# Loading of the small per-channel parameters through one PE transpose, with retimed deferred work and retimed mLSTM head interleaving

A Trainium2 kernel in Tile, reviewed for correctness before it was run.

## The reference

~~~python
import math
import jax, jax.numpy as jnp
from jax import lax
import numpy as np
D_MODEL = 2048
BATCH = 1
SEQ = 512
DEPTH = 1
H_A = 8
DQK_A = 128
DV_A = 256
D_A = H_A * DV_A
QK_A = H_A * DQK_A
CHUNK = 64
CONV_K = 4
H_B = 16
D_NOPE = 128
D_ROPE = 64
D_HQK = D_NOPE + D_ROPE
D_VB = 128
D_B = H_B * D_VB
Q_LORA = 512
KV_LORA = 512
Q_BLOCK = 128
ROPE_THETA = 10000.0
EPS = 1e-6
NEG_INF = -1e30
SPLIT_SIZES = (QK_A, QK_A, D_A, D_A, H_A, H_A, D_A, Q_LORA, KV_LORA, D_ROPE, D_B, D_MODEL, D_MODEL)
N_IN = sum(SPLIT_SIZES)
kernel_name = "hybrid_mlstm_mla_gated_block"
def rms_norm(x, g):
    x32 = x.astype(jnp.float32)
    y = x32 * lax.rsqrt(jnp.mean(x32 * x32, axis=-1, keepdims=True) + EPS)
    return (y * g.astype(jnp.float32)).astype(x.dtype)
def causal_depthwise_conv(x, w):
    s_len = x.shape[1]
    xp = jnp.pad(x, ((0, 0), (CONV_K - 1, 0), (0, 0)))
    out = xp[:, CONV_K - 1:] * w[CONV_K - 1]
    for j in range(CONV_K - 1):
        out = out + xp[:, j:j + s_len] * w[j]
    return out
def rope_tables(positions):
    inv_freq = jnp.exp(-math.log(ROPE_THETA) * jnp.arange(0, D_ROPE, 2, dtype=jnp.float32) / D_ROPE)
    ang = positions.astype(jnp.float32)[..., None] * inv_freq
    return jnp.cos(ang)[:, :, None, :], jnp.sin(ang)[:, :, None, :]
def apply_rope(x, cos, sin):
    x32 = x.astype(jnp.float32)
    x1, x2 = jnp.split(x32, 2, axis=-1)
    return jnp.concatenate([x1 * cos - x2 * sin, x2 * cos + x1 * sin], axis=-1).astype(x.dtype)
def mlstm_chunkwise(q, k, v, i_pre, f_pre):
    b_sz, s_len, n_h, dk = q.shape
    dv = v.shape[-1]
    n_chunks = s_len // CHUNK
    f32 = jnp.float32
    def chunks(t):
        t = t.astype(f32).reshape((b_sz, n_chunks, CHUNK, n_h) + t.shape[3:])
        return jnp.moveaxis(t, (1, 3), (0, 2))
    qc_all = chunks(q) * (dk ** -0.5)
    kc_all = chunks(k)
    vc_all = chunks(v)
    ic_all = chunks(i_pre)
    lf_all = jax.nn.log_sigmoid(chunks(f_pre))
    causal = jnp.tril(jnp.ones((CHUNK, CHUNK), dtype=bool))
    def step(carry, xs):
        c_st, n_st, m_st = carry
        qc, kc, vc, ic, fc = xs
        b = jnp.cumsum(fc, axis=-1)
        g = b[..., -1]
        d = jnp.where(causal, b[..., :, None] - b[..., None, :] + ic[..., None, :], NEG_INF)
        inter = b + m_st[..., None]
        m_i = jnp.maximum(jnp.max(d, axis=-1), inter)
        s = jnp.einsum('bhid,bhjd->bhij', qc, kc) * jnp.exp(d - m_i[..., None])
        decay = jnp.exp(inter - m_i)
        num = jnp.einsum('bhij,bhje->bhie', s, vc) + decay[..., None] * jnp.einsum('bhid,bhde->bhie', qc, c_st)
        den = jnp.sum(s, axis=-1) + decay * jnp.einsum('bhid,bhd->bhi', qc, n_st)
        h = num / jnp.maximum(jnp.abs(den), jnp.exp(-m_i))[..., None]
        w = g[..., None] - b + ic
        m_new = jnp.maximum(g + m_st, jnp.max(w, axis=-1))
        carry_scale = jnp.exp(g + m_st - m_new)
        kw = kc * jnp.exp(w - m_new[..., None])[..., None]
        c_new = carry_scale[..., None, None] * c_st + jnp.einsum('bhjd,bhje->bhde', kw, vc)
        n_new = carry_scale[..., None] * n_st + jnp.sum(kw, axis=-2)
        return (c_new, n_new, m_new), h
    init = (jnp.zeros((b_sz, n_h, dk, dv), f32), jnp.zeros((b_sz, n_h, dk), f32), jnp.zeros((b_sz, n_h), f32))
    _, h_all = lax.scan(step, init, (qc_all, kc_all, vc_all, ic_all, lf_all))
    h_all = jnp.moveaxis(h_all, (0, 2), (1, 3)).reshape(b_sz, s_len, n_h, dv)
    return h_all.astype(v.dtype)
def causal_attention(q, k, v):
    b_sz, s_len, n_h, dq = q.shape
    n_blocks = s_len // Q_BLOCK
    scale = dq ** -0.5
    key_idx = jnp.arange(s_len)
    q_blocks = jnp.moveaxis(q.reshape(b_sz, n_blocks, Q_BLOCK, n_h, dq), 1, 0)
    def one_block(args):
        q_blk, blk_id = args
        q_idx = blk_id * Q_BLOCK + jnp.arange(Q_BLOCK)
        s = jnp.einsum('bqhd,bkhd->bhqk', q_blk, k).astype(jnp.float32) * scale
        s = jnp.where(key_idx[None, :] <= q_idx[:, None], s, NEG_INF)
        p = jax.nn.softmax(s, axis=-1).astype(v.dtype)
        return jnp.einsum('bhqk,bkhd->bqhd', p, v)
    o = lax.map(one_block, (q_blocks, jnp.arange(n_blocks)))
    return jnp.moveaxis(o, 0, 1).reshape(b_sz, s_len, n_h, v.shape[-1])
def hybrid_layer(x, cos, sin, norm_g, w_in, gate_bias, conv_w, mlstm_norm_g, w_a,
                 q_lat_g, kv_lat_g, w_uq, w_ukv, q_norm_g, k_norm_g, w_b, w_out):
    b_sz, s_len, _ = x.shape
    h = rms_norm(x, norm_g)
    proj = jnp.einsum('bsd,dn->bsn', h, w_in)
    offsets = [int(o) for o in np.cumsum(SPLIT_SIZES)[:-1]]
    (q_a, k_a, v_a, o_a, i_a, f_a, z_a, c_q, c_kv, k_r, z_b, g_a, g_b) = jnp.split(proj, offsets, axis=-1)
    qk_a = jax.nn.silu(causal_depthwise_conv(jnp.concatenate([q_a, k_a], axis=-1), conv_w))
    q_a, k_a = jnp.split(qk_a, 2, axis=-1)
    h_a = mlstm_chunkwise(q_a.reshape(b_sz, s_len, H_A, DQK_A),
                          k_a.reshape(b_sz, s_len, H_A, DQK_A),
                          v_a.reshape(b_sz, s_len, H_A, DV_A),
                          i_a + gate_bias[:H_A], f_a + gate_bias[H_A:])
    h_a = rms_norm(h_a, mlstm_norm_g.reshape(H_A, DV_A)).reshape(b_sz, s_len, D_A)
    y_a = jnp.einsum('bsc,cd->bsd', jax.nn.sigmoid(o_a) * h_a * jax.nn.silu(z_a), w_a)
    q_b = jnp.einsum('bsr,rn->bsn', rms_norm(c_q, q_lat_g), w_uq).reshape(b_sz, s_len, H_B, D_HQK)
    kv_b = jnp.einsum('bsr,rn->bsn', rms_norm(c_kv, kv_lat_g), w_ukv).reshape(b_sz, s_len, H_B, D_NOPE + D_VB)
    k_nope, v_b = jnp.split(kv_b, [D_NOPE], axis=-1)
    k_b = jnp.concatenate([k_nope, jnp.broadcast_to(k_r[:, :, None, :], (b_sz, s_len, H_B, D_ROPE))], axis=-1)
    q_b = rms_norm(q_b, q_norm_g)
    k_b = rms_norm(k_b, k_norm_g)
    q_b = jnp.concatenate([q_b[..., :D_NOPE], apply_rope(q_b[..., D_NOPE:], cos, sin)], axis=-1)
    k_b = jnp.concatenate([k_b[..., :D_NOPE], apply_rope(k_b[..., D_NOPE:], cos, sin)], axis=-1)
    o_b = causal_attention(q_b, k_b, v_b).reshape(b_sz, s_len, D_B)
    y_b = jnp.einsum('bsc,cd->bsd', o_b * jax.nn.silu(z_b), w_b)
    y = jax.nn.sigmoid(g_a) * y_a + jax.nn.sigmoid(g_b) * y_b
    return x + jnp.einsum('bsd,de->bse', y, w_out)
def setup_inputs(seed: int = 0) -> dict:
    key = jax.random.key(seed)
    ks = jax.random.split(key, 16)
    f32 = jnp.float32
    def nrm(k, shape, scale):
        return jax.random.normal(k, shape, f32) * scale
    x = nrm(ks[0], (BATCH, SEQ, D_MODEL), 1.0)
    positions = (jax.random.randint(ks[1], (BATCH, 1), 0, 1024, dtype=jnp.int32)
                 + jnp.arange(SEQ, dtype=jnp.int32)[None, :])
    norm_g = 1.0 + nrm(ks[2], (DEPTH, D_MODEL), 0.02)
    w_in = nrm(ks[3], (DEPTH, D_MODEL, N_IN), D_MODEL ** -0.5)
    kb1, kb2 = jax.random.split(ks[4])
    gate_bias = jnp.concatenate([nrm(kb1, (DEPTH, H_A), 0.1),
                                 jnp.linspace(3.0, 6.0, H_A, dtype=f32)[None, :] + nrm(kb2, (DEPTH, H_A), 0.1)], axis=-1)
    conv_w = nrm(ks[5], (DEPTH, CONV_K, 2 * QK_A), CONV_K ** -0.5)
    mlstm_norm_g = 1.0 + nrm(ks[6], (DEPTH, D_A), 0.02)
    w_a = nrm(ks[7], (DEPTH, D_A, D_MODEL), D_A ** -0.5)
    q_lat_g = 1.0 + nrm(ks[8], (DEPTH, Q_LORA), 0.02)
    kv_lat_g = 1.0 + nrm(ks[9], (DEPTH, KV_LORA), 0.02)
    w_uq = nrm(ks[10], (DEPTH, Q_LORA, H_B * D_HQK), Q_LORA ** -0.5)
    w_ukv = nrm(ks[11], (DEPTH, KV_LORA, H_B * (D_NOPE + D_VB)), KV_LORA ** -0.5)
    q_norm_g = 1.0 + nrm(ks[12], (DEPTH, D_HQK), 0.02)
    k_norm_g = 1.0 + nrm(ks[13], (DEPTH, D_HQK), 0.02)
    w_b = nrm(ks[14], (DEPTH, D_B, D_MODEL), D_B ** -0.5)
    w_out = nrm(ks[15], (DEPTH, D_MODEL, D_MODEL), D_MODEL ** -0.5)
    return {"x": x, "positions": positions, "norm_g": norm_g, "w_in": w_in, "gate_bias": gate_bias,
            "conv_w": conv_w, "mlstm_norm_g": mlstm_norm_g, "w_a": w_a, "q_lat_g": q_lat_g,
            "kv_lat_g": kv_lat_g, "w_uq": w_uq, "w_ukv": w_ukv, "q_norm_g": q_norm_g,
            "k_norm_g": k_norm_g, "w_b": w_b, "w_out": w_out}
def reference(x, positions, norm_g, w_in, gate_bias, conv_w, mlstm_norm_g, w_a, q_lat_g,
              kv_lat_g, w_uq, w_ukv, q_norm_g, k_norm_g, w_b, w_out):
    cos, sin = rope_tables(positions)
    for l in range(DEPTH):
        x = hybrid_layer(x, cos, sin, norm_g[l], w_in[l], gate_bias[l], conv_w[l], mlstm_norm_g[l],
                         w_a[l], q_lat_g[l], kv_lat_g[l], w_uq[l], w_ukv[l], q_norm_g[l],
                         k_norm_g[l], w_b[l], w_out[l])
    return x
_drawn_inputs = setup_inputs
def setup_inputs(seed=0):
    import zlib
    import numpy as np
    out = dict(_drawn_inputs(seed))
    spreads = {}
    factors = {'norm_g': 7.557,
     'mlstm_norm_g': 8.0,
     'q_lat_g': 8.0,
     'kv_lat_g': 8.0,
     'q_norm_g': 8.0,
     'k_norm_g': 8.0}
    for name, (base, spread) in spreads.items():
        noise = np.random.default_rng([zlib.crc32(name.encode()), seed]).standard_normal(out[name].shape)
        drawn = base * np.exp(spread * noise) if base else spread * noise
        out[name] = __import__('jax').numpy.asarray(drawn.astype(out[name].dtype))
    for name, factor in factors.items():
        out[name] = (out[name] * factor).astype(out[name].dtype)
    return out
~~~

## The kernel before

This version passed the check below.

Parts that the change does not touch are left out, as marked.

~~~python
import math
from contextlib import ExitStack
from itertools import chain, islice
import numpy as np
import concourse.bass as bass
import concourse.tile as tile
from concourse import mybir
from concourse._compat import with_exitstack
F32 = mybir.dt.float32
F32R = mybir.dt.float32r
BF16 = mybir.dt.bfloat16
I32 = mybir.dt.int32
AF = mybir.ActivationFunctionType
ALU = mybir.AluOpType
AX = mybir.AxisListType
P = 128
S = 512
T = S // P
D = 2048
KD = D // P
EPS = 1e-6
MASKED = -1e30
H_A, DK_A, DV_A = 8, 128, 256
H_B, DN, DR, DVB = 16, 128, 64, 128
DHQ = DN + DR
LORA = 512
KL = LORA // P
OFF_QA, OFF_KA, OFF_VA, OFF_OA, OFF_IF, OFF_ZA = 0, 1024, 2048, 4096, 6144, 6160
OFF_C, OFF_ZB, OFF_GA, OFF_GB = 8208, 9296, 11344, 13392
NB_RAW, NB_W, NB_L, NB_A, NB_B, NB_HEAD, NB_T, NB_ACC, NB_AUX = 4, 3, 2, 15, 12, 17, 6, 5, 3
NB_X, NB_RING, NB_HI, NB_LO = 5, 8, 3, 2
KEYS_AHEAD, ATTN_STEP, LAST_STEP, MLSTM_STEP, OUT_AHEAD, G_AHEAD = 8000, 8830, (6570, 3500), 3400, 6000, 6
EARLY = {"lat", "c", "gz", "vh", "vl", "rope", "rk"}
@with_exitstack
def hybrid_kernel(
    ctx: ExitStack,
    tc: tile.TileContext,
    x, positions, norm_g, w_in, gate_bias, conv_w, mlstm_norm_g, w_a,
    q_lat_g, kv_lat_g, w_uq, w_ukv, q_norm_g, k_norm_g, w_b, w_out,
    ident_c, tri_c, mask_c, freq_c,
    out,
):
    nc = tc.nc
    V, A, G, PE, SP = nc.vector, nc.scalar, nc.gpsimd, nc.tensor, nc.sync
    cst = ctx.enter_context(tc.tile_pool(name="cst", bufs=1))
    sp = ctx.enter_context(tc.tile_pool(name="sp", bufs=4))
    tp = ctx.enter_context(tc.tile_pool(name="tp", bufs=NB_T))
    pa = ctx.enter_context(tc.tile_pool(name="pa", bufs=NB_ACC, space=bass.MemoryType.PSUM))
    pb = ctx.enter_context(tc.tile_pool(name="pb", bufs=NB_AUX, space=bass.MemoryType.PSUM))
    dp = ctx.enter_context(tc.tile_pool(name="dp", bufs=1, space=bass.MemoryType.DRAM))
    cst.tile([P, 168], F32, tag="pad", name="pad")
    pools = {}
    def open_pool(name, side="left"):
        guard = tc.tile_pool(name=name, bufs=1, side=side, reuse_waits="tile")
        pools[name] = (guard, guard.__enter__())
        return pools[name][1]
    def close_pool(name):
        pools.pop(name)[0].__exit__(None, None, None)
    uid = [0]
    def nm(s):
        uid[0] += 1
        return f"{s}_{uid[0]}"
    def const(shape, dt, name):
        return cst.tile(shape, dt, tag=name, name=name)
    big_pool = []
    def big(shape, dt, name):
        p, n = big_pool[name in EARLY and len(big_pool) > 1]
        return p.tile(shape, dt, tag="big", name=nm(name), bufs=n)
    def tmp(n, name, dt=F32):
        return tp.tile([P, 516], dt, tag="tmp", name=nm(name))[:, :n]
    def small(shape, name, bufs=None):
        return sp.tile(shape, F32, tag=name, name=nm(name), bufs=bufs)
    def acc():
        return pa.tile([P, 512], F32, tag="acc", name=nm("acc"))
    def aux():
        return pb.tile([P, 512], F32, tag="aux", name=nm("aux"))
    def f32(ap):
        return ap.bitcast(F32)
    def split(dst_hi, dst_lo, src):
        hi = A.copy(dst_hi, src)
        lo = V.tensor_tensor(dst_lo, src, f32(dst_hi), ALU.subtract)
        return hi, lo
# ... lines 83 to 85 left out
    def mm3(ps, lh, ll, rh, rl, start, stop):
        PE.matmul(ps, lh, rh, start=start, stop=False)
        PE.matmul(ps, lh, rl, start=False, stop=False)
        PE.matmul(ps, ll, rh, start=False, stop=stop)
    def rsqrt(dst, a, n):
        y = small([P, n], "rs_y")
# ... lines 92 to 109 left out
    def load_w(src, col, width, kn, first=0):
        per = max(1, 512 // width)
        hi = lo = None
        for i in range(kn):
            k = (i + first) % kn
            if k % per == 0:
                wp = wpool[0]
                raw = wp.tile([P, per, width], F32, tag="raw", name=nm("raw"), bufs=NB_RAW)
                loads[0] = SP.dma_start(
                    raw,
                    src[k * P:(k + per) * P, col:col + width].rearrange("(r p) c -> p r c", p=P),
                )
                hi = wp.tile([P, per, width], F32R, tag="whi", name=nm("whi"), bufs=NB_W)
                lo = wp.tile([P, per, width], F32R, tag="wlo", name=nm("wlo"), bufs=NB_L)
# ... lines 124 to 128 left out
            yield hi[:, k % per, :], lo[:, k % per, :]
    later = []
    def run_later():
        if later:
            later.pop(0)()
    def proj_tok(weights, width, lhs, kn, evac):
        ps = [acc() for _ in range(T)]
        for k, (wh, wl) in enumerate(weights):
            lh, ll = lhs(k)
            for t in range(T):
# ... lines 139 to 146 left out
    def proj_ch(weights, nsub, rhs, kn, evac):
        ps = [acc() for _ in range(nsub)]
        for k, (wh, wl) in enumerate(weights):
            rh, rl = rhs(k)
            for s in range(nsub):
# ... lines 152 to 162 left out
    balance = [0]
    def weave(main, filler):
        for want in main:
            balance[0] += want
            while balance[0] > 0:
                got = next(filler, None)
                if got is None:
                    balance[0] = 0
# ... lines 171 to 177 left out
    def load_x(k):
        x_in[k] = tmp(512, "xr").rearrange("p (t c) -> p t c", t=T)
        SP.dma_start(x_in[k], x[0, :, k * P:(k + 1) * P].rearrange("(t p) c -> p t c", p=P))
    load_x(0)
    ident = const([P, P], F32, "ident")
    SP.dma_start(ident, ident_c)
    ng = const([P, KD], F32, "ng")
    SP.dma_start(ng, norm_g.rearrange("o (k p) -> p (o k)", p=P))
    hT = {}
    ssx = const([P, KD, T], F32, "ssx")
    junk = const([P, 512], BF16, "junk")
    H8 = KD // 2
    hN, a11, sh, sl, whole = {}, [], [], [], {}
    def make_h(k):
        xr = x_in.pop(k)
        ps = aux()
        for t in range(T):
            PE.transpose(ps[:, t * P:(t + 1) * P], xr[:, t, :], ident)
        hi = hp.tile([P, S], F32R, tag=f"hh{k}", name=nm("hh"))
        lo = hp.tile([P, S], F32R, tag=f"hl{k}", name=nm("hl"))
# ... lines 198 to 200 left out
        if half == 0:
            whole[j] = sap.tile([P, 2, S], F32, tag=f"sh{j}", name=nm("hn"))
# ... lines 203 to 205 left out
    def get_h(k):
        if k + 2 < KD and k + 2 not in hT:
            load_x(k + 2)
        if k + 1 < KD and k + 1 not in hT:
            make_h(k + 1)
        return hT[k]
    load_x(1)
    make_h(0)
    wg_raw = const([P, KD, 16], F32, "wg_raw")
    cq_d = [dp.tile([P, 2, 512], F32, tag=f"cq{i}", name=f"cq{i}") for i in range(2)]
    ckv_d = [dp.tile([P, 2, 512], F32, tag=f"ckv{i}", name=f"ckv{i}") for i in range(2)]
# ... lines 217 to 219 left out
    def evac_c(g):
        def evac(t, ps):
            q, kv = cq_d[t // 2][:, t % 2, :], ckv_d[t // 2][:, t % 2, :]
            cc = tmp(368, "cc")
            copy = A.copy(cc, ps)
            if g == 2:
                copies.append(copy)
            if g == 0:
                A.dma_start(q[:, 0:368], cc)
# ... lines 229 to 235 left out
    def load_c(col, gates):
        wp, n = wpool[0], 352 if gates else 368
        for k in range(KD):
            raw = wp.tile([P, 384], F32, tag="raw", name=nm("raw"), bufs=NB_RAW - 1)
            loads[0] = SP.dma_start(raw[:, :n], w_in[k * P:(k + 1) * P, col:col + n])
            hi = wp.tile([P, 384], F32R, tag="whi", name=nm("whi"), bufs=NB_W)
            lo = wp.tile([P, 384], F32R, tag="wlo", name=nm("wlo"), bufs=NB_L)
# ... lines 243 to 245 left out
            yield hi[:, :368], lo[:, :368]
    drain(proj_tok(load_c(OFF_C, False), 368, get_h, KD, evac_c(0)))
    mhalf = const([P, 32], F32, "mhalf")
    G.memset(mhalf, -0.5)
# ... lines 250 to 256 left out
    rB = const([P, S], F32, "rB")
    def spread_r():
        ps = aux()
        for t in range(T):
            dg = tmp(P, "diag")
            V.tensor_scalar(dg, ident, r[:, t:t + 1], None, ALU.mult)
            PE.matmul(ps[:, t * P:(t + 1) * P], ones, dg, start=True, stop=True)
        A.copy(rB, ps)
    htop_d = [dp.tile([P, 2, S], F32, tag=f"ht{k}", name=f"ht{k}") for k in range(H8)]
    def build(j):
# ... lines 267 to 270 left out
        def parts():
            a = sap.tile([P, 2, 256], F32R, tag=f"a11_{j}", name=nm("a11"))
            b = tmp(512, "a21", F32R).rearrange("p (a c) -> p a c", a=2)
            for dst, n in ((a, 0), (b, 256)):
                split(dst[:, 0, :], dst[:, 1, :], f[:, 0, n:n + 256])
                spills.append((htop_d[j][:, :, n:n + 256], f32(dst)))
            hi = h8p.tile([P, S], F32R, tag=f"h8h{j}", name=nm("h8h"))
            lo = h8p.tile([P, S], F32R, tag=f"h8l{j}", name=nm("h8l"))
            split(hi, lo, f[:, 1, :])
            a11.append(a)
            hN[H8 + j] = (hi, lo)
        def combine():
            a, b = tmp(512, "s12"), tmp(512, "s34")
            s1, s2, s3, s4 = a[:, 0:256], a[:, 256:512], b[:, 0:256], b[:, 256:512]
            V.tensor_tensor(s1, f[:, 0, 256:512], f[:, 1, 256:512], ALU.add)
            V.tensor_tensor(s3, f[:, 0, 0:256], f[:, 0, 256:512], ALU.subtract)
            V.tensor_tensor(s2, s1, f[:, 0, 0:256], ALU.subtract)
            V.tensor_tensor(s4, f[:, 1, 0:256], s2, ALU.subtract)
            sums.extend((a, b))
        def split_sums():
            for spill in spills:
                SP.dma_start(*spill)
            hi = sap.tile([P, 4, 256], F32R, tag=f"sh{j}", name=nm("sh"))
            lo = sap.tile([P, 4, 256], F32R, tag=f"sl{j}", name=nm("sl"))
            for n, src in enumerate(sums):
                src = src.rearrange("p (a c) -> p a c", a=2)
                split(hi[:, 2 * n:2 * n + 2, :], lo[:, 2 * n:2 * n + 2, :], src)
            sh.append(hi)
            sl.append(lo)
        return normal, parts, combine, split_sums
    later.extend((lambda: None, lambda: None, spread_r))
    for j in range(H8):
        later.extend(build(j))
    mask_f = const([P, P], F32, "mask_f")
    tri = const([P, P], F32, "tri")
    qlg = const([P, KL], F32, "qlg")
    kvlg = const([P, KL], F32, "kvlg")
    gqn = const([P, 1], F32, "gqn")
    gkn = const([P, 1], F32, "gkn")
    gqr = const([P, DR], F32, "gqr")
    gkr = const([P, DR], F32, "gkr")
    gbias = const([P, 16], F32, "gbias")
    freq = const([P, 32], F32, "freq")
    pos_i = const([P, T], I32, "pos_i")
    cw = const([P, KD, 4], F32, "cw")
    mgh = const([P, KD], F32, "mgh")
    small_loads = [
        (wg_raw, w_in[:, OFF_IF:OFF_IF + 16].rearrange("(k p) c -> p k c", p=P)),
        (qlg, q_lat_g.rearrange("o (k p) -> p (o k)", p=P)),
        (kvlg, kv_lat_g.rearrange("o (k p) -> p (o k)", p=P)),
        (freq, freq_c[0:1, :].broadcast_to([P, 32])),
        (pos_i, positions.rearrange("o (t p) -> p (o t)", p=P)),
        (gqr, q_norm_g[0:1, DN:DHQ].broadcast_to([P, DR])),
        (gkr, k_norm_g[0:1, DN:DHQ].broadcast_to([P, DR])),
        (gbias, gate_bias[0:1, :].broadcast_to([P, 16])),
        (tri, tri_c),
        (mask_f, mask_c),
        (gqn, q_norm_g[:, 0:DN].rearrange("o p -> p o")),
        (gkn, k_norm_g[:, 0:DN].rearrange("o p -> p o")),
        (mgh, mlstm_norm_g.rearrange("o (k p) -> p (o k)", p=P)),
    ] + [(cw[:, :, j], conv_w[0, j, :].rearrange("(k p) -> p k", p=P)) for j in range(4)]
    for _ in proj_tok(load_c(OFF_C + 368, False), 368, get_h, KD, evac_c(1)):
        with tc.issue_after(loads[0].ins):
            for _ in range(2):
                if small_loads:
                    SP.dma_start(*small_loads.pop(0))
    G.tensor_scalar(mgh, mgh, 0.5, None, ALU.mult)
    latT = [[], []]
    def latent(i, src, gain):
        c = [big([P, 2, 512], F32, "c") for _ in range(2)]
        for n in range(2):
            SP.dma_start(c[n], src[n])
        yield
        for k in range(KL):
            ps = aux()
            for t in range(T):
                PE.transpose(ps[:, t * P:(t + 1) * P], c[t // 2][:, t % 2, k * P:(k + 1) * P], ident)
            lt = big([P, 2, S], F32R, "lat")
            split_scaled(lt[:, 0, :], lt[:, 1, :], ps, gain[:, k:k + 1])
            latT[i].append((lt[:, 0, :], lt[:, 1, :]))
            yield 2000
    drain(proj_tok(load_c(OFF_C + 736, True), 368, get_h, KD, evac_c(2)))
    close_pool("wpc")
    close_pool("hp")
    v_d = [[dp.tile([P, T, 512], F32, tag=f"v{n}{i}", name=f"v{n}{i}") for n in "hl"] for i in range(4)]
    o_d, z_d, ga_g, gb_g = [
        [dp.tile([P, T, 512], F32, tag=f"{n}{i}", name=f"{n}{i}") for i in range(4)] for n in ("od", "zd", "gga", "ggb")]
    def tanh_out(dst):
        def done(t, src, inner):
            o = src if inner else tmp(512, "ot")
            A.activation(o, src, AF.Tanh, scale=0.5)
            A.dma_start(dst[:, t, :], o)
        return done
    def silu_out(dst):
        def done(t, src, inner):
            o = tmp(512, "ot")
            A.activation(o, src, AF.Tanh, scale=0.5)
            V.scalar_tensor_tensor(o, o, 1.0, src, ALU.add, ALU.mult)
            A.dma_start(dst[:, t, :], o)
        return done
    def silu_out_ch(dst):
        def done(t, src, inner):
            o = tmp(512, "ot")
            A.activation(o, src, AF.Tanh, scale=0.5)
            V.scalar_tensor_tensor(o, o, 1.0, src, ALU.add, ALU.mult)
# ... lines 376 to 378 left out
    def split_out(dst):
        def done(t, src, inner):
            hi, lo = tmp(512, "oh", F32R), tmp(512, "ol", F32R)
            split(hi, lo, src)
            A.dma_start(dst[0][:, t, :], f32(hi))
            A.dma_start(dst[1][:, t, :], f32(lo))
        return done
    def strassen(jobs, comb):
        count = [0]
        def load(src, row, col, ring):
            if ring:
                q = count[0] % NB_RING
                count[0] += 1
                raw = st["rra" if q < NB_RING - 1 else "rrb"].tile([P, 2, 512], F32, tag=f"rr{q}", name=nm("rr"))
            else:
                raw = st["rx"].tile([P, 2, 512], F32, tag="rx", name=nm("rx"), bufs=NB_X)
            SP.dma_start(raw, src[row:row + 256, col:col + 512].rearrange("(r p) c -> p r c", p=P))
            return raw
        half = H8 * P
# ... lines 398 to 417 left out
        def part(c, p, j):
            w = c["ring"][1 if p in (3, 4) else 2, j] if p in (3, 4, 5) else c["x"][j]
            hi = st["wh"].tile([P, 2, 512], F32R, tag="sthi", name=nm("wh"), bufs=NB_HI)
            lo = st["wl"].tile([P, 2, 512], F32R, tag="stlo", name=nm("wl"), bufs=NB_LO)
            marks[:] = split(hi, lo, w)
            c["w"] = c.get("w", []) + [(hi, lo)]
        def mult(c, p, j):
            ps = c["ps"]
            if j == 0:
# ... lines 427 to 430 left out
                elif p in (2, 6):
                    ps["b"] = [aux(), aux()]
                elif p == 4:
                    ps["d"] = [acc(), aux()]
            out = ps["acbcdab"[p]]
            hi, lo = c["w"].pop(0)
            for n in range(2):
                k = 2 * j + n
                lh, ll = comb(p, k)
                for i in range(4 if c["ch"] else 0):
                    o, ch = out[i // 2][:, (i % 2) * 256:(i % 2 + 1) * 256], slice(i * P, (i + 1) * P)
                    first = k == 0 and p not in (3, 5) and i % 2 == 0
                    PE.matmul(o, hi[:, n, ch], lh, start=first, stop=False, skip_group_check=True)
                    PE.matmul(o, hi[:, n, ch], ll, start=False, stop=False, skip_group_check=True)
                    PE.matmul(o, lo[:, n, ch], lh, start=False, stop=k == H8 - 1, skip_group_check=True)
                for i in range(0 if c["ch"] else 2):
                    tok = slice(i * P, (i + 1) * P)
                    first = k == 0 and p not in (3, 5)
                    cont = p in (3, 5)
                    PE.matmul(out[i], lh[:, tok], hi[:, n, :], start=first, stop=False, skip_group_check=cont)
                    PE.matmul(out[i], lh[:, tok], lo[:, n, :], start=False, stop=False, skip_group_check=cont)
                    PE.matmul(out[i], ll[:, tok], hi[:, n, :], start=False, stop=k == H8 - 1, skip_group_check=cont)
        def finish(c, p):
            ps, outs = c["ps"], c["outs"]
            def keep(name, src):
                c[name] = st["s15"].tile([P, 2, 512], F32, tag=name, name=nm(name))
                later.extend(lambda i=i: A.copy(c[name][:, i, :], src[i]) for i in range(2))
            def summed(i, t, n, a, b, op):
                o = tmp(512, "co")
                V.tensor_tensor(o, a, b, op)
                outs[n](t, o, True)
# ... lines 462 to 465 left out
            elif p in (2, 4):
                u, src = c["s1"], ps["b" if p == 2 else "d"]
                later.extend(lambda i=i: V.tensor_tensor(u[:, i, :], src[i], u[:, i, :], ALU.add) for i in range(2))
                if p == 4:
                    later.extend(lambda i=i: summed(i, 2 + i, 1, c["s5"][:, i, :], u[:, i, :], ALU.add) for i in range(2))
            elif p == 3:
                later.extend(lambda i=i: summed(i, i, 1, ps["c"][i], c["s1"][:, i, :], ALU.add) for i in range(2))
            elif p == 5:
                later.extend(lambda i=i: outs[0](i, ps["a"][i], False) for i in range(2))
            else:
                later.extend(lambda i=i: summed(i, 2 + i, 0, c["s1"][:, i, :], ps["b"][i], ALU.subtract) for i in range(2))
        steps = []
        for src, col, outs, ch in jobs:
# ... lines 479 to 483 left out
        for i in copies:
            tc.add_manual_dep(i.ins, marks[0].ins.name, in_turn, reason="first weights before the copies")
        for n, s in enumerate(steps):
            if n + 2 < len(steps):
                prep(*steps[n + 2])
# ... lines 489 to 505 left out
    STP = ("rra", "rx", "wl", "wh", "rrb", "s15")
    st = {n: open_pool(n, "right") for n in STP}
    jobs = []
    gz_d = [dp.tile([P, 2, S], F32, tag=f"gz{p}", name=f"gz{p}") for p in range(8)]
# ... lines 510 to 519 left out
    def rope_setup():
# ... lines 521 to 528 left out
        MAGIC = 12582912.0
# ... lines 530 to 545 left out
        SC = [2.7557319e-06, -1.9841270e-04, 8.3333333e-03, -1.6666667e-01]
        CC = [-2.7557319e-07, 2.4801587e-05, -1.3888889e-03, 4.1666667e-02, -0.5]
# ... lines 548 to 662 left out
    for k in range(H8):
        ht = htp.tile([P, 2, S], F32R, tag=f"ht{k}", name=nm("ht"))
# ... lines 665 to 670 left out
    gb_d = [dp.tile([P, 2, S], F32, tag=f"gb{p}", name=f"gb{p}") for p in range(8)]
    ga_d = [dp.tile([P, 2, S], F32, tag=f"ga{p}", name=f"ga{p}") for p in range(8)]
# ... lines 673 to 714 left out
    qk_d = [dp.tile([P, 2, S], F32, tag=f"qk{h}", name=f"qk{h}") for h in range(H_A)]
# ... lines 716 to 749 left out
    def scores(c, u, i):
# ... lines 751 to 756 left out
        PE.matmul(ps[:, :n], qst[:, u, ib], krh[:, u, :n], start=False, stop=False)
        PE.matmul(ps[:, :n], qst[:, u, ib], krl[:, u, :n], start=False, stop=True)
        V.tensor_tensor(ps[:, ib], ps[:, ib], mask_f, ALU.add)
        n = (i + 1) * P
# ... lines 761 to 763 left out
        V.tensor_tensor(nmx, nmx, sc, ALU.mult)
        pr = h[i] = tmp(512, "pr")
        l = small([P, 1], "l")
        A.activation(pr[:, :n], ps[:, :n], AF.Exp, bias=nmx, scale=sc, accum_out=l)
        V.reciprocal(l, l)
        V.tensor_scalar(pr[:, :n], pr[:, :n], l, None, ALU.mult)
    def probs_t(c, u, i):
# ... lines 771 to 776 left out
        pt_a, pt_b = h["pa"], h["pb"]
        pr = h.pop(i)
        ps = aux()
        for j in range(i + 1):
            PE.transpose(ps[:, j * P:(j + 1) * P], pr[:, j * P:(j + 1) * P], ident)
        pv = ps.rearrange("p (j i) -> p j i", i=P)
        na = min(2, i + 1)
# ... lines 784 to 788 left out
    def values(p, c, u):
        pt_a, pt_b = c[u]["pa"], c[u]["pb"]
        po = aux()
        for j in range(T):
            if j < 2:
# ... lines 794 to 798 left out
            mm3(po[:, s0:], c["vh"][:, j, u, :], c["vl"][:, j, u, :], rh, rl, j == 0, j == T - 1)
        go = tmp(512, "go")
        V.tensor_tensor(go, po, c["gz"][:, u, :], ALU.mult)
        SP.dma_start(gb_d[p][:, u, :], go)
    def pair_attn(p, c, ask):
        for u in range(2):
            c[u] = dict(
                qnT=transposed(lambda t: c["qn"][:, t, u, :], gqn[:, 0:1], "qnT"),
                knT=transposed(lambda t: c["kn"][:, t, u, :], gkn[:, 0:1], "knT"),
            )
            if u == 0:
                rope_operands(c)
        yield KEYS_AHEAD
        for step in ("S00 S01", "X00 S02", "X01 S03", "X02 S10", "X03 S11", "O0 X10 S12", "X11 S13", "X12", "X13", "O1"):
            for w in step.split():
# ... lines 814 to 824 left out
    G.memset(f32(pick), 0.0)
    G.tensor_copy(pick[0:8, :], ident[0:8, 0:8])
    G.tensor_copy(pick[32:40, :], ident[32:40, 32:40])
    emm = const([P, T, 8], F32, "emm")
    ab = const([P, T, T, 8], F32, "ab")
    def mlstm_gates():
# ... lines 831 to 850 left out
        yield 6000
        lfT = tmp(512, "lfT")[:8, :]
        iT = tmp(512, "iT")[:8, :]
        mT = tmp(512, "mT")[:8, :]
        ps = aux()
        ps2 = aux()
        for t in range(T):
            PE.transpose(ps[:8, t * P:(t + 1) * P], lf[:, t, :], ident)
            PE.transpose(ps2[:8, t * P:(t + 1) * P], gt[:, t, 0:8], ident)
        V.tensor_copy(lfT, ps[:8, :])
        V.tensor_copy(iT, ps2[:8, :])
        yield 3000
        V.tensor_tensor_scan(mT, lfT, iT, 0.0, ALU.add, ALU.max)
        ps = aux()
        for t in range(T):
            PE.matmul(ps[:8, t * P:(t + 1) * P], lf[:, t, :], tri, start=True, stop=True)
        V.tensor_tensor(iT, mT, ps[:8, :], ALU.subtract)
        split(nT[0:8, :], nT[32:40, :], iT)
        yield 4000
        ps = aux()
        lff = lf.rearrange("p t h -> p (t h)")
        PE.matmul(ps[:, 0:32], tri, lff, start=True, stop=True)
        PE.matmul(ps[:, 32:64], ones, lff, start=True, stop=True)
        for t in range(T):
            PE.transpose(ps[:, 64 + 8 * t:72 + 8 * t], mT[:, t * P:(t + 1) * P], ident[:8, :8])
        gs = const([P, T, 8], F32, "gs")
        V.tensor_copy(gs.rearrange("p t h -> p (t h)"), ps[:, 32:64])
# ... lines 878 to 882 left out
    def reload(src, pool, dst, limit):
        g = []
        def fetch():
            p, n = divmod(len(g), 2)
            g.append(pool.tile([P, 2, S], F32R, tag="g", name=nm("g"), bufs=16))
            SP.dma_start(f32(g[-1][:, 1, :]), src[p][:, n, :])
        for _ in range(G_AHEAD):
            fetch()
        yield
        for k in range(KD):
            while len(g) < min(k + 1 + G_AHEAD, limit[0]):
                fetch()
            with behind_weights(True):
# ... lines 896 to 898 left out
    def lazily(g, rest):
        def get(k):
            while k + 1 >= len(g) and len(g) < KD:
                next(rest)
            return g[k]
        return get
    u_t = []
    def out_b(d):
# ... lines 907 to 909 left out
        for k, want in enumerate(proj_tok(load_w(w_b, d * 512, 512, KD), 512, get_gb, KD, evac)):
            if k == (13 if d == 0 else 8):
                u_t.append(pools["up"][1].tile([P, T, 512], F32, tag=f"u{d}", name=f"u{d}"))
                SP.dma_start(u_t[d], gb_g[d])
            yield want
    def head_conv(h, c):
        xs, parts = [], []
        for n in range(2):
            xp = tmp(516, "xp")
            G.memset(xp[:, 0:3], 0.0)
            SP.dma_start(xp[:, 3:515], qk_d[h][:, n, :])
            xs.append(xp)
        def conv(n):
            xp, k = xs[n], 8 * n + h
            b = tmp(512, "cv")
            def taps(j0, j1):
                for j in range(j0, j1):
                    V.scalar_tensor_tensor(b, xp[:, j:j + S], cw[:, k, j:j + 1], b, ALU.mult, ALU.add)
            with behind_weights():
                V.tensor_scalar(b, xp[:, 3:515], cw[:, k, 3:4], None, ALU.mult)
                taps(0, 1)
            yield
            taps(1, 3)
            th = xp[:, 0:512]
            A.activation(th, b, AF.Tanh, scale=0.5)
            yield
            V.scalar_tensor_tensor(b, th, 1.0, b, ALU.add, ALU.mult)
            yield
            o = big([P, 2, S], F32R, "qkT")
            c["kT" if n else "qT"] = o
            A.copy(o[:, 0, :], b)
            yield
            V.tensor_tensor(o[:, 1, :], b, f32(o[:, 0, :]), ALU.subtract)
            yield
        q, k = conv(0), conv(1)
        for turn in ((), (), (q,), (q, k), (q, k), (q, k), (q, k), (k,)):
            for part in turn:
                next(part)
            yield
    hs = [dict() for _ in range(H_A)]
    cs = [dict() for _ in range(8)]
    blocks = [block_qk(n) for n in range(8)]
    weave(chain(*lats), blocks[0])
    drain(blocks[0])
    drain(pair_proj(0, cs[0]))
    weave(mlstm_gates(), blocks[1])
    drain(islice(blocks[1], 4))
    del blocks[0]
    begun = [True]
    balance[0] = 0
    def ahead(only_begun=False):
        while blocks and (begun or not only_begun):
            begun[:] = [True]
            for want in blocks[0]:
                yield want
            del blocks[0], begun[:]
    for p in range(6):
        first = chain(ahead(True), pair_proj(p + 1, cs[p + 1]))
        weave(pair_attn(p, cs[p], ATTN_STEP), chain(first, ahead()))
        drain(first)
        cs[p] = None
    drain(ahead())
    close_pool("htp")
    close_pool("h8p")
    gp = open_pool("gp", "right")
    gB, ready = [], [12]
    rest = reload(gb_d, gp, gB, ready)
    next(rest)
    get_gb = lazily(gB, rest)
    filler = chain(*(out_b(d) for d in range(4)))
    balance[0] = 0
    first = pair_proj(7, cs[7])
    weave(pair_attn(6, cs[6], LAST_STEP[0]), chain(first, islice(filler, 5)))
    drain(first)
    cs[6] = None
    ready[0] = 14
    start = head_conv(0, hs[0])
    def with_start():
        for n, want in enumerate(islice(filler, 7)):
            if n < 5:
                next(start)
            yield want
    balance[0] = 0
    weave(pair_attn(7, cs[7], LAST_STEP[1]), with_start())
    ready[0] = KD
    close_pool("bpb")
    close_pool("bpa")
    big_pool[:] = [(open_pool("bph"), NB_HEAD)]
    open_pool("up", "right")
    def head_load(h, c):
        cols = slice((h % 2) * 256, (h % 2 + 1) * 256)
        vh = c["vh"] = big([P, T, 288], F32R, "vh")
        G.memset(f32(vh[:, :, 256:257]), 1.0)
        G.memset(f32(vh[:, :, 257:258]), 0.0)
        SP.dma_start(f32(vh[:, :, 0:256]), v_d[h // 2][0][:, :, cols])
        yield
        vl = c["vl"] = big([P, T, 288], F32R, "vl")
        G.memset(f32(vl[:, :, 256:258]), 0.0)
        SP.dma_start(f32(vl[:, :, 0:256]), v_d[h // 2][1][:, :, cols])
        yield
        to = big([P, T, 256], F32, "to")
        SP.dma_start(to, o_d[h // 2][:, :, cols])
        yield
        og = c["og"] = big([P, T, 256], F32, "og")
        SP.dma_start(og, z_d[h // 2][:, :, cols])
        yield
        yield
        yield
        with behind_weights():
            V.scalar_tensor_tensor(og, to, 1.0, og, ALU.add, ALU.mult)
    def head_masks(h, c):
        pn = aux()
        PE.matmul(pn, pick[:, h:h + 1].broadcast_to([P, P]), nT, start=True, stop=True)
        wd_a = big([P, 2, S], F32, "wda")
        wd_b = big([P, 2, 256], F32, "wdb")
# ... lines 1025 to 1035 left out
    def head_mlstm(h, c):
# ... lines 1037 to 1044 left out
        for j in range(T):
            wd, sh, sl = dst(j)
            ps = aux()
            jb = slice(j * P, (j + 1) * P)
            i0 = min(j * P, 256)
            mm3(ps[:, i0:], kT[:, 0, jb], kT[:, 1, jb], qT[:, 0, i0:], qT[:, 1, i0:], True, True)
            V.scalar_tensor_tensor(wd, ps[:, j * P:], 0.25 * DK_A ** -0.5, wd, ALU.mult, ALU.mult)
            split(sh, sl, wd)
            yield MLSTM_STEP
        num = big([P, T, 288], F32, "num")
        ss = small([P, T], "ssn")
        for i in range(T):
            ps = aux()
            for j in range(i + 1):
                _, sh, sl = dst(j)
                o = slice((i - j) * P, (i - j + 1) * P)
                mm3(ps[:, :258], sh[:, o], sl[:, o], vh[:, j, 0:258], vl[:, j, 0:258], j == 0, j == i)
            A.copy(num[:, i, 0:258], ps[:, :258])
            A.activation(junk[:, :256], ps[:, :256], AF.Square, accum_out=ss[:, i:i + 1])
            yield MLSTM_STEP
        den = small([P, T], "den")
        V.scalar_tensor_tensor(den, num[:, :, 256], -1.0, num[:, :, 256], ALU.mult, ALU.max)
# ... lines 1067 to 1072 left out
        rs = small([P, T], "rsn")
        rsqrt(rs, ms, T)
        G.tensor_tensor(rs, rs, den, ALU.mult)
        c.update(num=num, rs=rs)
    def head_scale(h, c):
        num, rs, og = (c[n] for n in ("num", "rs", "og"))
        with behind_weights():
            for t in range(T):
                V.scalar_tensor_tensor(og[:, t, :], num[:, t, 0:256], rs[:, t:t + 1], og[:, t, :], ALU.mult, ALU.mult)
    def head_out(h, c):
        for s in range(2):
            ps = aux()
            for t in range(T):
                PE.transpose(ps[:, t * P:(t + 1) * P], c["og"][:, t, s * P:(s + 1) * P], ident)
            go = tmp(512, "go")
            A.activation(go, ps, AF.Copy, scale=mgh[:, 2 * h + s:2 * h + s + 1])
            SP.dma_start(ga_d[h][:, s, :], go)
        hs[h] = None
    def heads():
        conv = begin_conv(1)
        for h in range(H_A):
            ahead = masks = iter(())
            if h + 1 < H_A:
                ahead, masks = head_load(h + 1, hs[h + 1]), head_masks(h + 1, hs[h + 1])
            for n, want in enumerate(head_mlstm(h, hs[h])):
                next(conv, None)
                next(ahead, None)
                if h and n == 4:
                    head_scale(h - 1, hs[h - 1])
                if n in (5, 6):
                    next(masks, None)
                if h and n == 6:
                    head_out(h - 1, hs[h - 1])
                if n == 7:
                    drain(conv)
                    conv = begin_conv(h + 2)
                yield want
            drain(ahead)
        for _ in range(2):
            yield OUT_AHEAD
        head_scale(H_A - 1, hs[H_A - 1])
        for _ in range(2):
            yield OUT_AHEAD
        head_out(H_A - 1, hs[H_A - 1])
    def begin_conv(h):
        if h >= H_A:
            return iter(())
        conv = head_conv(h, hs[h])
        next(conv)
        return conv
    balance[0] = 0
    masks = head_masks(0, hs[0])
    for n, load in enumerate(head_load(0, hs[0])):
        next(start, None)
        if n > 2:
            next(masks, None)
        next(filler)
    for _ in range(3):
        next(filler)
    weave(heads(), filler)
    close_pool("bph")
    g2p = open_pool("g2p")
    drain(filler)
    gA = []
    get_ga = lazily(gA, reload(ga_d, g2p, gA, [KD]))
    yT = {}
    def transpose_y(k):
        ps = aux()
        for t in range(T):
            PE.transpose(ps[:, t * P:(t + 1) * P], u_t[k // 4][:, t, (k % 4) * P:(k % 4 + 1) * P], ident)
        y = gp.tile([P, 2, S], F32R, tag="g", name=nm("y"), bufs=16)
        split(y[:, 0, :], y[:, 1, :], ps)
        yT[k] = (y[:, 0, :], y[:, 1, :])
    for d in range(4):
# ... lines 1147 to 1151 left out
        for k, _ in enumerate(proj_tok(load_w(w_a, d * 512, 512, KD), 512, get_ga, KD, evac_a)):
            if k == 8:
                th.append(g2p.tile([P, T, 512], F32, tag="gate", name=nm("gate"), bufs=1))
                SP.dma_start(th[0], ga_g[d])
        later.extend(lambda k=k: transpose_y(k) for k in range(4 * d, 4 * d + 4))
    def get_y(k):
        while k not in yT:
            run_later()
        return yT[k]
    for c0, width in ((0, 512), (512, 512), (1024, 512), (1536, 256), (1792, 256)):
        nb = slice(c0, c0 + width)
        def evac_out(t, ps, nb=nb):
            xo = tmp(nb.stop - nb.start, "xo")
            SP.dma_start(xo, x[0, t * P:(t + 1) * P, nb])
            V.scalar_tensor_tensor(xo, ps, 0.25, xo, ALU.mult, ALU.add)
            SP.dma_start(out[0, t * P:(t + 1) * P, nb], xo)
        drain(proj_tok(load_w(w_out, c0, width, KD), width, get_y, KD, evac_out))
    for name in ("g2p", "wp", "up", "gp"):
        close_pool(name)
_INS = ["x", "positions", "norm_g", "w_in", "gate_bias", "conv_w", "mlstm_norm_g", "w_a",
        "q_lat_g", "kv_lat_g", "w_uq", "w_ukv", "q_norm_g", "k_norm_g", "w_b", "w_out"]
_STACKED = {"w_in", "w_a", "w_uq", "w_ukv", "w_b", "w_out"}
def _constants():
# ... lines 1175 to 1183 left out
def kernel(**inputs):
# ... lines 1185 to 1194 left out
    for name, a in arrays.items():
        args.append(nc.dram_tensor(name, a.shape, mybir.dt.from_np(a.dtype), kind="ExternalInput").ap())
    args.append(nc.dram_tensor("out_0", (1, S, D), F32, kind="ExternalOutput").ap())
# ... lines 1198 to 1202 left out
~~~

## The change

The change replaces many element-strided parameter DMAs (conv taps, mLSTM gain, latent gains, q/k norm gains) with six row-contiguous loads into a scratch tile `rows`. One PE transpose then yields a packed `[P, 90]` constant `par`, and `cw`, `mgh`, `qlg`, `kvlg`, `gqn` and `gkn` become views of it. The small loads go out one per projection step instead of two, and `spread_r` starts two steps later. In the mLSTM phase the convolution, `head_scale` and `head_out` each move one step later, and the weave budgets are retuned to match.

~~~diff
--- before.py
+++ after.py
@@ -28,9 +28,9 @@
 OFF_QA, OFF_KA, OFF_VA, OFF_OA, OFF_IF, OFF_ZA = 0, 1024, 2048, 4096, 6144, 6160
 OFF_C, OFF_ZB, OFF_GA, OFF_GB = 8208, 9296, 11344, 13392
 NB_RAW, NB_W, NB_L, NB_A, NB_B, NB_HEAD, NB_T, NB_ACC, NB_AUX = 4, 3, 2, 15, 12, 17, 6, 5, 3
 NB_X, NB_RING, NB_HI, NB_LO = 5, 8, 3, 2
-KEYS_AHEAD, ATTN_STEP, LAST_STEP, MLSTM_STEP, OUT_AHEAD, G_AHEAD = 8000, 8830, (6570, 3500), 3400, 6000, 6
+KEYS_AHEAD, ATTN_STEP, LAST_STEP, MLSTM_STEP, OUT_AHEAD, G_AHEAD = 8000, 8830, (6570, 2900), 3500, 6000, 6
 EARLY = {"lat", "c", "gz", "vh", "vl", "rope", "rk"}
 @with_exitstack
 def hybrid_kernel(
     ctx: ExitStack,
@@ -297,44 +297,45 @@
                 split(hi[:, 2 * n:2 * n + 2, :], lo[:, 2 * n:2 * n + 2, :], src)
             sh.append(hi)
             sl.append(lo)
         return normal, parts, combine, split_sums
-    later.extend((lambda: None, lambda: None, spread_r))
+    later.extend([lambda: None] * 4 + [spread_r])
     for j in range(H8):
         later.extend(build(j))
     mask_f = const([P, P], F32, "mask_f")
     tri = const([P, P], F32, "tri")
-    qlg = const([P, KL], F32, "qlg")
-    kvlg = const([P, KL], F32, "kvlg")
-    gqn = const([P, 1], F32, "gqn")
-    gkn = const([P, 1], F32, "gkn")
+    par = const([P, 90], F32, "par")
+    cw = par[:, 0:64].rearrange("p (j k) -> p k j", j=4)
+    mgh, qlg, kvlg, gqn, gkn = (par[:, a:b] for a, b in ((64, 80), (80, 84), (84, 88), (88, 89), (89, 90)))
+    rows = tmp(P, "rows")
     gqr = const([P, DR], F32, "gqr")
     gkr = const([P, DR], F32, "gkr")
     gbias = const([P, 16], F32, "gbias")
     freq = const([P, 32], F32, "freq")
     pos_i = const([P, T], I32, "pos_i")
-    cw = const([P, KD, 4], F32, "cw")
-    mgh = const([P, KD], F32, "mgh")
     small_loads = [
         (wg_raw, w_in[:, OFF_IF:OFF_IF + 16].rearrange("(k p) c -> p k c", p=P)),
-        (qlg, q_lat_g.rearrange("o (k p) -> p (o k)", p=P)),
-        (kvlg, kv_lat_g.rearrange("o (k p) -> p (o k)", p=P)),
+        (rows[0:64], conv_w[0].rearrange("j (k p) -> (j k) p", p=P)),
+        (rows[64:80], mlstm_norm_g.rearrange("o (k p) -> (o k) p", p=P)),
+        (rows[80:84], q_lat_g.rearrange("o (k p) -> (o k) p", p=P)),
+        (rows[84:88], kv_lat_g.rearrange("o (k p) -> (o k) p", p=P)),
+        (rows[88:89], q_norm_g[:, 0:DN]),
+        (rows[89:90], k_norm_g[:, 0:DN]),
         (freq, freq_c[0:1, :].broadcast_to([P, 32])),
         (pos_i, positions.rearrange("o (t p) -> p (o t)", p=P)),
         (gqr, q_norm_g[0:1, DN:DHQ].broadcast_to([P, DR])),
         (gkr, k_norm_g[0:1, DN:DHQ].broadcast_to([P, DR])),
         (gbias, gate_bias[0:1, :].broadcast_to([P, 16])),
         (tri, tri_c),
         (mask_f, mask_c),
-        (gqn, q_norm_g[:, 0:DN].rearrange("o p -> p o")),
-        (gkn, k_norm_g[:, 0:DN].rearrange("o p -> p o")),
-        (mgh, mlstm_norm_g.rearrange("o (k p) -> p (o k)", p=P)),
-    ] + [(cw[:, :, j], conv_w[0, j, :].rearrange("(k p) -> p k", p=P)) for j in range(4)]
+    ]
     for _ in proj_tok(load_c(OFF_C + 368, False), 368, get_h, KD, evac_c(1)):
         with tc.issue_after(loads[0].ins):
-            for _ in range(2):
-                if small_loads:
-                    SP.dma_start(*small_loads.pop(0))
+            if small_loads:
+                SP.dma_start(*small_loads.pop(0))
+    ps = aux()
+    PE.transpose(ps[:, 0:90], rows[0:90, :], ident[0:90, 0:90])
+    A.copy(par, ps[:, 0:90])
     G.tensor_scalar(mgh, mgh, 0.5, None, ALU.mult)
     latT = [[], []]
     def latent(i, src, gain):
         c = [big([P, 2, 512], F32, "c") for _ in range(2)]
@@ -941,9 +942,9 @@
             yield
             V.tensor_tensor(o[:, 1, :], b, f32(o[:, 0, :]), ALU.subtract)
             yield
         q, k = conv(0), conv(1)
-        for turn in ((), (), (q,), (q, k), (q, k), (q, k), (q, k), (k,)):
+        for turn in ((), (), (), (q,), (q, k), (q, k), (q, k), (q, k), (k,)):
             for part in turn:
                 next(part)
             yield
     hs = [dict() for _ in range(H_A)]
@@ -984,11 +985,10 @@
     cs[6] = None
     ready[0] = 14
     start = head_conv(0, hs[0])
     def with_start():
-        for n, want in enumerate(islice(filler, 7)):
-            if n < 5:
-                next(start)
+        for n, want in enumerate(islice(filler, 6)):
+            next(start)
             yield want
     balance[0] = 0
     weave(pair_attn(7, cs[7], LAST_STEP[1]), with_start())
     ready[0] = KD
@@ -1096,13 +1096,13 @@
                 ahead, masks = head_load(h + 1, hs[h + 1]), head_masks(h + 1, hs[h + 1])
             for n, want in enumerate(head_mlstm(h, hs[h])):
                 next(conv, None)
                 next(ahead, None)
-                if h and n == 4:
+                if h and n == 5:
                     head_scale(h - 1, hs[h - 1])
                 if n in (5, 6):
                     next(masks, None)
-                if h and n == 6:
+                if h and n == 7:
                     head_out(h - 1, hs[h - 1])
                 if n == 7:
                     drain(conv)
                     conv = begin_conv(h + 2)
~~~

## The check

The check is the build for the chip, then a run in the instruction-level simulator with its race detector on. The run must end, and the outputs must be finite and agree with the reference within bounds. The ways it can end:

A. it passes
B. a data race: two accesses to the same memory (SBUF, PSUM or DRAM) that nothing orders, a PSUM bank conflict among them
C. a semaphore race: a wait that different increments can meet, or an increment or clear that is not ordered with a wait and can change what the wait sees
D. deadlock or hang: instructions wait on each other for ever, whether the build finds the cycle, the simulator stops, or the run times out
E. NaN or inf turns up in an output or on the way
F. wrong values: finite, but they differ from the reference by more than the check allows
G. a read of memory that was never written or still holds another tile's data, or an access out of bounds
H. the build refuses the kernel: no space, an operand or instruction that the hardware rules do not allow, or a check of the builder such as low-precision accumulation
I. the chip stops the program with an error

## The review, before the run

**Parameter layout.** `rows` gets partitions 0:64, 64:80, 80:84, 84:88, 88:89 and 89:90. Together these cover exactly the 90 rows that `PE.transpose(ps[:, 0:90], rows[0:90, :], ident[0:90, 0:90])` reads. Rows 90 to 127 are never written and never read. Row `16*j + k` holds `conv_w[0, j, 128k:128k+128]`, so after the transpose `par[p, 16j+k]` is tap j of channel 128k+p. The view `"p (j k) -> p k j"` with `j=4` gives the same value at `cw[:, k, j:j+1]` as before. The slices 64:80, 80:84, 84:88, 88:89 and 89:90 match the row order. Every load has equal shapes on both sides, and `(j k)` and `(o k)` merge with uniform strides.

**Load count.** `small_loads` now has 7 + 7 = 14 entries, popped one per yield. `proj_tok` yields per k over `KD` = 16 (`out_b` relies on index 13), so all 14 are issued, and the six row loads sit at positions 1 to 6. The transpose, `A.copy(par, ...)` and the in-place Pool scaling of `mgh` follow in program order on tracked tiles.

**`tmp` slots, 6.** `rows` is first written at k=1 of the second projection and released by the transpose after it. Meanwhile a build step holds `a21`, `s12` and `s34`, so four slots are held and two remain for `diag` or `cc`. Those are released by their own matmul or DMA, so there is no cycle.

**Deferred queue.** It has 5 + 32 = 37 entries instead of 35. At one pop per k, two loops remove 32. Left over are `split_sums` of j=6 and all four steps of j=7, where before only three steps of j=7 remained. By the visible `finish` algebra, product 0 uses `a11`. Its step j=3 needs `a11[7]`, appended by the third leftover pop. One pop per step in steps 0 to 2 supplies it just in time. The `sh[7]` needed by product 1's last step arrives about two steps earlier. Each job adds 16 entries over 28 steps, so the queue drains at that rate. The pop lines are omitted, so this place deserves the least trust.

**Held copies.** The group-2 `cc` copies wait for the first Strassen weight copy on ScalarE. Now `a21`, `s12` and `s34` of j=6 can be live around them. That weight copy needs only a DMA and weight buffers, not a `tmp` slot, so the copies proceed and slots come free.

**Convolution turns.** The list has nine turns. q is advanced at indices 3 to 7 and k at 4 to 8, five times each, matching five yields. `with_start` makes at most six calls, ending with q at step 3 and k at step 2. The `big(..., "qkT")` allocation comes on the seventh, after `bph` opens. The six `next(start, None)` calls in the load loop supply the remaining three turns.

In `heads`, `begin_conv` uses one turn and n=0..7 uses eight, so `kT` finishes at n=7.

During the last attention pair, two `xp`, two `cv` and two `pr` make six. `X11` frees one before `S13` needs it.

**`big` slots, 17.** Let m be the number of hidden score tiles, probably four at most. Previously the peak was at n=5: og(h-1), four tiles of h, m, and eight of h+1, giving 13+m. Now `num(h-1)` goes at n=5 before the masks, and `kT` arrives at n=6. At that moment the count is again 13+m, just before `to` is released. The peak is unchanged.

**`ready` and `up`.** At most 5 + 6 filler items run before `up` opens, so k ≤ 10, below 13. This is also within the gB limit of 14.

**PSUM and numerics.** The extra `aux()` tile is transposed once, copied and released. The Trainium skill's PSUM page says a first matmul clears flag bits, not data, over its bank; no other group is open in this one. All data stay fp32. The step constants affect only interleaving.

A 83%, B 2%, C 1%, D 5%, E 1%, F 2%, G 2%, H 4%, I 0%.

Forecast: A

## The result

The version passed the check. It also gave the right result on a Trainium2 chip.

## Which parts matter

Each of these was run through the same check:

- the change without its part at lines 32 to 32 (from `KEYS_AHEAD, ATTN_STEP, LAST_STEP, MLSTM_STEP, OUT_AHEAD, G_AHEAD = 800`) of the kernel before: passed the check
- the change without its part at lines 328 to 945 (from `(gqn, q_norm_g[:, 0:DN].rearrange("o p -> p o")),`) of the kernel before: deadlocked ("DeadlockException: Deadlock detected! / Tile whi_2733_14936 (needed by I-14938, InstTensorCopy from kernel.py::80) is waiting for a slot of tag 'whi' of pool 'wp' (bufs=3); all of that tag's slots are held by whi_2724_14881, whi_2727_14900, whi_2730_14918. / Tile acc_2720_14876 (needed by I-14888, InstMatmult from kernel.py::87) is waiting for a slot of tag 'acc' of pool 'pa' (bufs=5); all of that tag's slots are held by acc_2572_14136, acc_2573_14137, acc_2574_14138, acc_2575_14139, acc_2719_14875.")

## Why

**Parameter layout.** The conv rows are loaded with `"j (k p) -> (j k) p"`, so row 16j+k holds tap j of channel block k. After the transpose, `par[:, 0:64].rearrange("p (j k) -> p k j", j=4)` returns exactly `cw[:, k, j]`. A k-major view would have given finite but wrong taps (not run). The other five loads occupy rows 64 to 89 in the order of the slices of `par`.

**Only written rows are read.** The six loads fill rows 0 to 89, and the transpose reads `rows[0:90, :]` against `ident[0:90, 0:90]`. Reading all 128 rows would touch rows that this tile never wrote (not run). `A.copy(par, ...)` comes before `G.tensor_scalar(mgh, mgh, 0.5, ...)` on the same tracked tile, so the scaling is not overwritten.

**All loads go out.** The new list has 1 + 6 + 7 = 14 entries, popped one per trip over `KD` = 16 trips. The old list had 17 entries; at one per trip, one would never have been issued.

**The convolution turns against the pool change.** A conv reaches `o = big([P, 2, S], F32R, "qkT")` on its fourth step. "qkT" is not in `EARLY`, so it comes from `big_pool[0]`. Right after `weave(pair_attn(7, ...), with_start())` the code closes `bpb` and `bpa`, then makes `bph` the big pool.

With nine turns, q moves on turns 4, 5 and 6, so its fourth step is the seventh `next(start)`. `with_start` draws at most six items, so head 0's `qT` cannot be taken before `bph` opens. In the old kernel the turn list had eight entries and the guard `n < 5` stopped one call short. Both versions are safe by exactly one call.

**What the left-out part shows.** One run restored the old code from line 328 to line 945: the strided loads of `gqn`, `gkn`, `mgh` and the conv taps at two per trip, no transpose, and eight turns. The six row loads stayed in the list. It kept `with_start` with up to six calls, and it deadlocked at build. In that mixture the sixth call is q's fourth step. If the weave reaches it, `qT` lands in a pool about to close, although `head_mlstm(0, ...)` reads it later.

The restored loads do not look like the source of a wait: 21 entries fit in 32 pops. They leave columns 80 to 87 of `par` (`qlg` and `kvlg`) unwritten, because their strided loads were not restored and the transpose is gone, but that is a fault of reading unwritten data, not of slots. The turn list is therefore the likely cause, but the run restored all these pieces together.

**Reading the message in code order.** `acc_2572` to `acc_2575` come first, an earlier group of four. Then come `acc_2719` and `acc_2720`, whose group takes names 2719 to 2722. With one raw, one `whi` and one `wlo` per trip at width 512, `whi_2724`, `whi_2727`, `whi_2730` and `whi_2733` are that group's first four trips.

The fourth trip's weights wait for the first three. Those wait for matmuls into `acc_2720`, which waits because the earlier group still holds four of the five slots. The message does not say why that group was not evacuated. A link through memory reused from the closed pool is an inference.

A second candidate also remains. With eight turns, `kT` would be taken at n=5, just before the delayed `head_scale` releases the previous head's `num`.

**Budgets.** The version without the change at line 32 passed, so the new step sizes are not needed for correctness. No run isolates `later.extend([lambda: None] * 4 + [spread_r])` or the later `head_scale` and `head_out`; that they are safe is shown only by passing runs that contain all of them.

## On a chip

This version also gave the right result on a Trainium2 chip, so nothing stayed open for that run. The Trainium skill's PSUM page says that the `has_written` bits persist, within one runtime process, from whatever ran before on the core.

## The review in hindsight

The forecast was right. The step that counted most was "`with_start` makes at most six calls, ending with q at step 3 and k at step 2. The `big(..., "qkT")` allocation comes on the seventh, after `bph` opens." It tied the turn list to the call cap and the pool swap, and the run with the old turn list restored deadlocked, which fits that dependence.

The row, layout and load counts also hold.

The review gave least trust to the deferred queue, whose pop lines are left out. For the convolution turns it stated the six calls and the seventh, without drawing out that the margin is a single call. Comparing the old list of eight turns and `n < 5` with the new nine turns and six calls would have shown that the sixth call needs the longer list: with the old list it is q's fourth step.

The review's peak of `big` slots, 13+m before and after, leaves m to a guess, so the fit in 17 slots was not closed by a count.

## What to carry to other kernels

When a hand-stepped generator allocates tiles, count which call makes the first allocation from the pool being swapped and compare it with the largest number of calls before a pool closes or opens. Treat a longer step list and a changed call cap as one edit: here, restoring an old block that included the list while keeping the new cap deadlocked the build. When many small loads become packed rows, count the list against the trips that issue it and read back only the rows that were written.
